# A change to a kernel

A Trainium2 kernel in Tile. Each change is traced through the code before it is run; then its result is given, and at the end why.

## The inputs

From the reference program:

~~~python
D_MODEL = 1024
BATCH = 1
SEQ = 256
DEPTH = 2
CHUNK = 64
Q_BLOCK = 128
NORM_EPS = 1e-6
POOL_WIDTH = D_MODEL // 4
POOL_GROUPS = 4
POOL_GROUP_DIM = POOL_WIDTH // POOL_GROUPS
POOL_WINDOWS = (2, 4, 8, 16)
CONV_WIDTH = D_MODEL // 4
CONV_K = 3
SGU_WIDTH = D_MODEL // 4
SGU_GROUPS = 4
SGU_GROUP_DIM = SGU_WIDTH // SGU_GROUPS
SGU_SEG = 128
DIFF_HEADS = 4
DIFF_QK_DIM = 64
DIFF_V_DIM = 2 * DIFF_QK_DIM
ATTN_WIDTH = DIFF_HEADS * DIFF_V_DIM
REL_BUCKETS = 32
REL_MAX_DIST = 128
N_SOFTMAX_MAPS = 2 * DIFF_HEADS
N_BRANCH = 4
D_FF = 2816
N_EXPERTS = 8
TOP_K = 2
D_FF_EXPERT = 3584
N_DENSE = (DEPTH + 1) // 2
N_MOE = DEPTH // 2
OFF_POOL = 0
OFF_CONV = OFF_POOL + POOL_WIDTH
OFF_SGU = OFF_CONV + 3 * CONV_WIDTH
OFF_ATTN = OFF_SGU + 2 * SGU_WIDTH
OFF_GATE = OFF_ATTN + 3 * ATTN_WIDTH
IN_COLS = OFF_GATE + N_BRANCH * D_MODEL
kernel_name = "hybrid_pool_conv_sgu_diffattn_moe"
~~~

The reference program's inputs, by name, type and shape:

~~~text
x: float32 [1, 256, 1024]
rel_bias: float32 [32, 8]
norm1_g: float32 [2, 1024]
w_in: float32 [2, 1024, 7168]
pool_w: float32 [2, 4, 64, 64]
pool_scale: float32 [2, 256]
conv_w: float32 [2, 3, 256]
sgu_ln_g: float32 [2, 256]
sgu_w: float32 [2, 4, 128, 128]
sgu_b: float32 [2, 4, 128]
q_norm_g: float32 [2, 64]
k_norm_g: float32 [2, 64]
diff_lambda: float32 [2, 4, 64]
subln_g: float32 [2, 128]
w_branch_pool: float32 [2, 256, 1024]
w_branch_conv: float32 [2, 256, 1024]
w_branch_sgu: float32 [2, 256, 1024]
w_branch_attn: float32 [2, 512, 1024]
w_out: float32 [2, 1024, 1024]
norm2_g: float32 [2, 1024]
ffn_w_gate_up: float32 [1, 1024, 5632]
ffn_w_down: float32 [1, 2816, 1024]
router_w: float32 [1, 1024, 8]
moe_w_gate_up: float32 [1, 8, 1024, 7168]
moe_w_down: float32 [1, 8, 3584, 1024]
~~~

## The kernel

This version passes the check below. Parts that the changes do not touch are left out, as marked.

~~~python
import math
from contextlib import ExitStack
import numpy as np
import concourse.bass as bass
import concourse.tile as tile
from concourse import mybir
from concourse._compat import with_exitstack
F32 = mybir.dt.float32
F32R = mybir.dt.float32r
I32 = mybir.dt.int32
U32 = mybir.dt.uint32
AF = mybir.ActivationFunctionType
OP = mybir.AluOpType
AX = mybir.AxisListType
S = 256
D = 1024
KT = 8
HEADS = 4
OFF_POOL, OFF_CONV, OFF_SGU, OFF_ATTN, OFF_GATE = 0, 256, 1024, 1536, 3072
IN_COLS = 7168
D_FF = 2816
FE = 3584
# ... lines 23 to 29 stand in the diff
RAW_MORE = 3
AHEAD = 4
HL_BUFS = 6
@with_exitstack
def trunk(ctx: ExitStack, tc: tile.TileContext, x, rel_bias, norm1_g, w_in, pool_w, pool_scale,
          conv_w, sgu_ln_g, sgu_w, sgu_b, q_norm_g, k_norm_g, diff_lambda, subln_g,
          w_branch_pool, w_branch_conv, w_branch_sgu, w_branch_attn, w_out, norm2_g,
          ffn_w_gate_up, ffn_w_down, router_w, moe_w_gate_up, moe_w_down,
          c_bucket, c_count, out):
    nc = tc.nc
    mm = nc.tensor.matmul
    V = nc.vector
    A = nc.scalar
    const = ctx.enter_context(tc.tile_pool(name="const", bufs=1))
    rawp = ctx.enter_context(tc.tile_pool(name="raw", bufs=RAW_BUFS))
    hlp = ctx.enter_context(tc.tile_pool(name="hl", bufs=HL_BUFS))
    psm = ctx.enter_context(tc.tile_pool(name="psm", bufs=4, space=bass.MemoryType.PSUM))
    dram = ctx.enter_context(tc.tile_pool(name="scratch", bufs=1, space=bass.MemoryType.DRAM))
    ctx.enter_context(tc.manual_schedule())
    def cols(w, c0):
        return (w[:, c0:c0 + 256].rearrange("(k p) c -> p k c", p=128), (8, 256))
    def rows(w, r0):
        return (w[r0:r0 + 256, :].rearrange("(k p) c -> p k c", p=128), (2, 1024))
    def wide(w, half, c0):
        return (w[half * 512:half * 512 + 512, c0:c0 + 512].rearrange("(k p) c -> p k c", p=128), (4, 512))
    blocks = []
    for l in range(2):
        def gates(b):
            return [cols(w_in[l], OFF_GATE + b * D + 256 * i) for i in range(4)]
        def projection(w):
            return [rows(w[l], 256 * i) for i in range(w.shape[1] // 256)]
        def branch(b, w):
            g = gates(b)
            return g[:1] + projection(w) + g[1:]
        blocks += [cols(w_in[l], OFF_ATTN + 256 * i) for i in range(5)]
        blocks += [cols(w_in[l], OFF_POOL), cols(w_in[l], OFF_ATTN + 256 * 5)]
        blocks += [cols(w_in[l], OFF_CONV + 256 * i) for i in range(3)]
        blocks += branch(0, w_branch_pool)
        blocks += [cols(w_in[l], OFF_SGU + 256), cols(w_in[l], OFF_SGU)]
        blocks += branch(1, w_branch_conv) + branch(2, w_branch_sgu) + branch(3, w_branch_attn)
        blocks += projection(w_out)
        if l == 0:
            n = D_FF // 256
            for j in range(n + 1):
                if j < n:
                    blocks += [cols(ffn_w_gate_up[0], 256 * j), cols(ffn_w_gate_up[0], D_FF + 256 * j)]
                if j:
                    blocks += [rows(ffn_w_down[0], 256 * (j - 1))]
    GE = FE // 512
# ... lines 79 to 85 stand in the diff
    def expert_blocks(paired=frozenset()):
        for i in range(NG + 1):
            if i < NG:
                e, j = divmod(i, GE)
                for c0 in (512 * j, FE + 512 * j):
                    blocks.extend(later(wide, moe_w_gate_up, e, half, c0) for half in range(2))
                if e in paired:
                    plain.add(2 * len(blocks) - 3)
            if i:
                e, j = divmod(i - 1, GE)
                if i == NG:
                    blocks.extend(later(wide, moe_w_down, e, j, c0) for c0 in (0, 512))
                else:
                    blocks.extend(later(rows, moe_w_down, e, 512 * j + r0) for r0 in (0, 256))
    dense_blocks = len(blocks)
    more = {}
    expert_blocks(PAIRED)
    pos = {"prep": 0, "use": 0}
    ready = {}
    raw = {}
    fetched = set()
    def fetch(u):
        i, half = divmod(u, 2)
        if u in fetched:
            return
        src, (a, c) = blocks[i]
        if callable(src):
            src = src()
        hs = slice(half * a // 2, (half + 1) * a // 2)
        if half == 0:
            n = (i - dense_blocks) % (RAW_BUFS + RAW_MORE)
            pool = more["p"] if i >= dense_blocks and n >= RAW_BUFS else rawp
            raw[i] = pool.tile([128, a, c], F32, tag="raw", name="raw")
        if i < 2 or i >= len(blocks) - 4:
            fetched.add(u)
            nc.sync.dma_start(raw[i][:, hs], src[:, hs])
        else:
            fetched.update((u, u + 1))
            nc.sync.dma_start(raw[i], src)
    def prep(u, later=None):
        fetch(u)
        i, half = divmod(u, 2)
        a, c = blocks[i][1]
        t = raw[i][:, half * a // 2:(half + 1) * a // 2]
        if u in plain:
            ready[u] = (t, None)
            return
        h = hlp.tile([128, a // 2, c], F32R, tag="h", name="wh")
        lo = hlp.tile([128, a // 2, c], F32R, tag="l", name="wl")
        A.copy(h, t)
        ready[u] = (h, lo)
        def low(E=V):
            E.tensor_sub(lo, t, h.bitcast(F32))
        if later is None:
            low()
        else:
            later.append(low)
    def prep_to(u, later=None):
        while pos["prep"] <= u:
            prep(pos["prep"], later)
            pos["prep"] += 1
    def nxt():
        u = pos["use"]
        pos["use"] += 1
        prep_to(min(u + AHEAD, 2 * len(blocks) - 1))
        return ready.pop(u)
    def mm3(o, lh, ll, rh, rl, start, stop):
        mm(o, lh, rh, start=start, stop=False, skip_group_check=True)
        mm(o, lh, rl, start=False, stop=False, skip_group_check=True)
        mm(o, ll, rh, start=False, stop=stop, skip_group_check=True)
    loaded = {"set": None}
    TANH_SETS = ("exp_and_others", "gelu_and_others", "silu_and_others")
    def act_set(*names):
        if loaded["set"] not in names:
            A.preload_act_table_set(names[0])
            loaded["set"] = names[0]
    LN_EXP = "natural_log_exp_and_others"
    psa = {}
    def bank(tag="mm"):
        return (psm if tag == "mm" else psa["p"]).tile([128, 512], F32, tag=tag, name=tag)
# ... lines 166 to 181 left out
    V.tensor_scalar(ident, jp, 0.0, None, op0=OP.is_equal)
# ... lines 183 to 186 left out
    g2c = cv[:, 24:32]
    dense = ExitStack()
    dw = dense.enter_context(tc.tile_pool(name="dense", bufs=1))
    psa["p"] = dense.enter_context(tc.tile_pool(name="psa", bufs=4, space=bass.MemoryType.PSUM))
# ... lines 191 to 196 left out
    oneh = dw.tile([32, 384], F32, tag="at", name="oneh")
# ... lines 198 to 210 left out
    def rsqrt(name, ss, n, r2=None, first=G, pool=dw):
# ... lines 212 to 216 left out
        first.tensor_scalar(v, ss, 1.0 / n, EPS, op0=OP.mult, op1=OP.add)
        V.tensor_scalar(r.bitcast(I32), v.bitcast(I32), -0.5, float(0x5F3759DF), op0=OP.mult, op1=OP.add)
# ... lines 219 to 227 left out
    def norm_in(b, g):
        for k in (2 * b, 2 * b + 1):
            A.activation(xh[:, k], hT[:, k], AF.Copy, scale=g[:, k:k + 1])
            V.scalar_tensor_tensor(xl[:, k], hT[:, k], g[:, k:k + 1], xh[:, k].bitcast(F32),
                                   op0=OP.mult, op1=OP.subtract)
    def norm_sq(src=None):
        for b in range(4):
            sqs[b] = work(b)
            A.activation(sqs[b], v2(src[b]) if src else hT[:, 2 * b:2 * b + 2], AF.Square)
# ... lines 237 to 240 left out
    def norm_a():
        ps = bank()
# ... lines 243 to 245 left out
        nr["tok"] = rsqrt("n", ps[:, 0:2], D, first=V)
    def norm_b():
        ps = bank()
# ... lines 249 to 251 left out
    def cm_block(ps, mid=None):
        for half in range(2):
# ... lines 254 to 256 left out
            for kk in range(4):
                k = half * 4 + kk
                for n in range(2):
                    c = slice(n * 128, n * 128 + 128)
                    mm3(ps[:, n * S:n * S + S], h[:, kk, c], lo[:, kk, c], xh[:, k], xl[:, k],
                        k == 0 and n == 0, k == KT - 1)
    def tm_block(ps, mid=None):
        for half in range(2):
            first = pos["use"] == 0
# ... lines 266 to 268 left out
            if first:
                ki = [(kk, i, slice(i * 128, i * 128 + 128)) for kk in range(4) for i in range(2)]
                for kk, i, t in ki:
                    mm(ps[:, i * S:i * S + S], xh[:, kk, t], h[:, kk], start=kk == 0 and i == 0, stop=False,
                       skip_group_check=True)
                    mm(ps[:, i * S:i * S + S], xl[:, kk, t], h[:, kk], start=False, stop=False,
                       skip_group_check=True)
                for kk, i, t in ki:
                    mm(ps[:, i * S:i * S + S], xh[:, kk, t], lo[:, kk], start=False, stop=False,
                       skip_group_check=True)
                continue
            for kk in range(4):
                k = half * 4 + kk
                for i in range(2):
                    t = slice(i * 128, i * 128 + 128)
                    mm3(ps[:, i * S:i * S + S], xh[:, k, t], xl[:, k, t], h[:, kk], lo[:, kk],
                        k == 0 and i == 0, k == KT - 1)
    def row_block(accs, yh, yl, k0, first, last, hook=None):
        def part(b, k, w):
            for n in range(2):
                c = slice((2 * b + n) * 128, (2 * b + n + 1) * 128)
                mm3(accs[b][:, n * S:n * S + S], w[0][:, 0, c], w[1][:, 0, c], yh[:, k0 + k], yl[:, k0 + k],
                    first and n == 0 and k == 0, last and k == 1)
# ... lines 292 to 299 left out
        ps = xin[b] = bank("ac")
# ... lines 301 to 304 left out
    def x_split(b):
        src = v2(xin[b])
        for n in range(2):
            A.activation(xh[:, 2 * b + n], src[:, n], AF.Copy, scale=cv[:, 2 * b + n:2 * b + n + 1])
        for n in range(2):
            k = 2 * b + n
            V.scalar_tensor_tensor(xl[:, k], src[:, n], cv[:, k:k + 1], xh[:, k].bitcast(F32),
# ... lines 312 to 316 left out
        ps = bank()
# ... lines 318 to 320 left out
    ps = bank()
# ... lines 322 to 332 left out
    def back(t):
        (part, (step, n)) = t.ap
        return bass.AP(tensor=t.tensor, offset=t.offset + (n - 1) * step, ap=[part, [-step, n]])
    bias = dw.tile([128, 8, 256], F32, name="bias")
    ps = bank()
# ... lines 338 to 345 left out
    def place_bias():
        nc.gpsimd.dma_start(bias, bass.AP(tensor=relb.tensor, offset=relb.offset + 1,
# ... lines 348 to 351 left out
        ps = bank()
        nc.tensor.transpose(ps[:, 0:128], vrow, ident)
        V.tensor_copy(cv[:, 16:128], ps[:, 16:128])
    def token_mix(l, done):
# ... lines 356 to 360 left out
        def loads():
            dl = dw.tile([128, 4, 64], F32, tag="g1", name="dl")
            nc.gpsimd.dma_start(dl, bass.AP(tensor=diff_lambda.tensor, offset=diff_lambda.offset + l * 256,
# ... lines 364 to 366 left out
            pw = dw.tile([128, 2, 128], F32, tag="at", name="pw")
# ... lines 368 to 370 left out
            for s in range(2):
                h = slice(s * 64, s * 64 + 64)
                nc.gpsimd.dma_start(pw[h, :, h], pool_w[l, s:4:2].rearrange("t c d -> c t d"))
                nc.gpsimd.dma_start(sb[h], bass.AP(tensor=sgu_b.tensor, offset=sgu_b.offset + (l * 4 + s) * 128,
                                                   ap=[[0, 64], [256, 2], [1, 128]]))
            nc.gpsimd.dma_start(lg, bass.AP(tensor=sgu_ln_g.tensor, offset=sgu_ln_g.offset + l * 256,
# ... lines 377 to 427 left out
        def qk_flip(b):
            def f():
# ... lines 430 to 437 left out
                else:
                    A.activation(o, v2(ps), AF.Copy, scale=small["kg"])
            return f
        def va_evac(b):
            def f(ps):
                for i in range(2):
                    A.activation(va[:, i, b * 256:b * 256 + 256], ps[:, i * S:i * S + S], AF.Copy,
                                 scale=nr["tok"][:, i:i + 1])
# ... lines 446 to 448 left out
        def att_s(h):
            def f():
# ... lines 451 to 455 left out
                for (a, z), q, n in ((halves[0], slice(128, 256), 256), (halves[1], slice(0, 128), 128)):
                    for m in range(2):
                        r = slice(m * 64, m * 64 + 64)
                        mm(pss[m][:, a:z], qk[0][r, h, q], qk[1][r, h, 0:n], start=True, stop=True)
                for m in range(2):
                    for i, (a, z) in enumerate(halves):
# ... lines 462 to 465 left out
                for m in range(2):
                    for i, (a, z) in enumerate(halves):
# ... lines 468 to 471 left out
        def att_d(h):
            def f():
# ... lines 474 to 476 left out
                for i, (a, z) in enumerate(halves):
                    V.tensor_scalar(e[:, 1, a:z], e[:, 1, a:z], sm[:, 1, i:i + 1], None, op0=OP.mult)
                for i, (a, z) in enumerate(halves):
# ... lines 480 to 483 left out
        def att_t(h):
            def f():
                e = att[h]
                ps = bank()
                for j, c in enumerate((256, 0, 128)):
                    nc.tensor.transpose(ps[:, j * 128:j * 128 + 128], e[:, 0, c:c + 128], ident)
                at = dw.tile([128, 384], F32, tag="at", name="at")
# ... lines 491 to 494 left out
        def att_o(h):
            def f():
# ... lines 497 to 500 left out
                c = slice(h * 128, h * 128 + 128)
# ... lines 502 to 520 left out
        def att_split(p):
            def f():
# ... lines 523 to 530 left out
                A.activation(h, v2(ps), AF.Copy, scale=small["sg"])
# ... lines 532 to 535 left out
        def split(key, src):
            ys[key] = (dw.tile([128, 2, S], F32R, tag="ysh", name="ysh"),
                       dw.tile([128, 2, S], F32R, tag="ysl", name="ysl"))
            A.copy(ys[key][0], src)
            V.tensor_sub(ys[key][1], src, ys[key][0].bitcast(F32))
        def pool_evac(ps):
            for i, n in enumerate(("pa", "p2", "p4")):
# ... lines 543 to 545 left out
        def pool_sums():
            e = 16 + S
            lo, hi = slice(0, 64), slice(64, 128)
            pa, p2, p4 = w["pa"], w["p2"], w["p4"]
            pd = w["pd"] = work(3)
            def take(part, t, src, win):
                V.tensor_mul(pd[part, t, 0:16], src[part, t, 16:32], count[part, t])
                V.scalar_tensor_tensor(pd[part, t, 16:], src[part, t, 32:], 1.0 / win, pa[part, t, 32:],
# ... lines 554 to 563 left out
        def pool_mix():
# ... lines 565 to 567 left out
            for t in range(2):
                A.activation(w["pd"][:, t], ps[:, t * S:t * S + S], AF.Copy, scale=psc[:, t:t + 1])
# ... lines 570 to 595 left out
        def v_evac(ps):
            vn = w["vn"] = work(1)
            act_set("gelu_and_others")
            for i in range(2):
                A.activation(vn[:, i], ps[:, i * S:i * S + S], AF.Gelu, scale=nr["tok"][:, i:i + 1],
# ... lines 601 to 635 left out
        def gate_evac(b, j):
            def f(ps):
# ... lines 638 to 642 left out
                A.activation(g, g, AF.Tanh, scale=0.5)
# ... lines 644 to 681 left out
        for h, i in enumerate((7, 11, 15, 19)):
# ... lines 683 to 686 left out
        for p, t in enumerate(((20, 21, 22), (24, 25, 26))):
# ... lines 688 to 690 left out
        for i in side:
            side[i].sort(key=lambda f: 0 if "att_t" in f.__qualname__ else 1)
# ... lines 693 to 698 left out
        def block(f, kind=cm_block, first=(), last=()):
            ps = bank()
            kind(ps)
            for s in first:
# ... lines 703 to 707 left out
        def gates(b, y):
            for j in range(4):
                block(gate_evac(b, j), first=[lambda: merged_split(0)] if b == 3 and j == 3 else ())
# ... lines 711 to 716 left out
        block(qk_evac(0), tm_block, first=() if l else (lambda: norm_sq(xin),), last=(loads,) if l else ())
        block(qk_evac(1), tm_block, first=() if l else (x_keep,))
# ... lines 719 to 737 left out
    def residual(accs, scale, done):
        def f(b):
            V.scalar_tensor_tensor(hT[:, 2 * b:2 * b + 2], v2(accs[b]), scale, hT[:, 2 * b:2 * b + 2],
# ... lines 741 to 751 left out
    def ffn(done):
# ... lines 753 to 773 left out
        for j in range(n + 1):
            if j < n:
                pg = bank()
                cm_block(pg, (lambda: scaled(*first)) if j == 1 else None)
# ... lines 778 to 783 left out
                else:
                    first = pg, pu
# ... lines 786 to 789 left out
    moe = ctx.enter_context(ExitStack())
    rwg = const.tile([128, KT, NE], F32, name="rwg")
    nc.gpsimd.dma_start(rwg, router_w[0].rearrange("(k p) e -> p k e", p=128))
    V.tensor_mul(rwg, rwg, g2c[:, :, None].to_broadcast([128, KT, NE]))
    iota8 = const.tile([128, NE], F32, name="iota8")
    nc.gpsimd.iota(iota8, pattern=[[1, NE]], base=0, channel_multiplier=0, allow_small_or_imprecise_dtypes=True)
    tri = const.tile([128, 128], F32, name="tri")
    V.tensor_scalar(tri, jp, 0.0, None, op0=OP.is_gt)
    slots = const.tile([128, 128], F32, name="slots")
    nc.gpsimd.iota(slots, pattern=[[1, 128]], base=0, channel_multiplier=0, allow_small_or_imprecise_dtypes=True)
# ... lines 800 to 816 left out
    def tok_hi(half, i):
        c = slice(half * 512, half * 512 + 512)
        A.copy(th[:, i, c], tok[half, i])
    def tok_lo(half, i):
        c = slice(half * 512, half * 512 + 512)
        V.tensor_sub(tl[:, i, c], tok[half, i], th[:, i, c].bitcast(F32))
    def tok_sq(half, i, s):
        A.activation(s.rearrange("p n t -> p (n t)"), tok[half, i], AF.Square, accum_out=ssq[:, half, i:i + 1])
    def routed(b):
        if b:
            logits(b - 1)
        if b == 2:
            to_tokens(0)
        if b == 3:
            for i in range(2):
                tok_hi(0, i)
                tok_lo(0, i)
            for i in range(2):
                tok_sq(0, i, work(i))
    token_mix(1, routed)
    logits(3)
    to_tokens(1)
    for i in range(2):
        tok_hi(1, i)
    for i in (1, 0):
        tok_sq(1, i, work(i))
    h2 = const.tile([128, 2, D], F32, tag="h", name="h2")
    def tok_keep(half, i):
        A.copy(h2[:, i, half * 512:half * 512 + 512], tok[half, i])
    tok_keep(1, 1)
    lg = const.tile([128, 2, NE], F32, name="lg")
    V.tensor_copy(lg, tok["l"][:, 0:16].rearrange("p (i e) -> p i e", i=2))
    top = const.tile([128, 2, 8], F32, name="top")
    idx = const.tile([128, 2, 8], U32, name="idx")
    idf = const.tile([128, 2, 2], F32, name="idf")
    msk = const.tile([128, 2, 2, NE], F32, name="msk")
    M = const.tile([128, 2, NE], F32, name="M")
    for i in range(2):
        V.max(top[:, i], lg[:, i, 0:8])
        V.max_index(idx[:, i], top[:, i], lg[:, i, 0:8])
    V.tensor_copy(idf, idx[:, :, 0:2])
    for i in range(2):
        V.tensor_tensor(msk[:, i], iota8[:, None, :].to_broadcast([128, 2, NE]),
                        idf[:, i, :, None].to_broadcast([128, 2, NE]), op=OP.is_equal)
    V.tensor_add(M, msk[:, :, 0], msk[:, :, 1])
    keep_warm(K1)
    pp = bank()
    mm(pp[:, 0:8], tri, M[:, 0], start=True, stop=False, skip_group_check=True)
    mm(pp[:, 8:16], ones, M[:, 0], start=False, stop=False, skip_group_check=True)
    mm(pp[:, 8:16], tri, M[:, 1], start=False, stop=True, skip_group_check=True)
    posm = const.tile([128, 2, NE], F32, name="posm")
    V.tensor_scalar(posm, M, -4096.0, 4096.0, op0=OP.mult, op1=OP.add)
    V.tensor_add(posm, posm, pp[:, 0:16].rearrange("p (i e) -> p i e", i=2))
    keep_warm(K2)
    dense.close()
    if RAW_MORE:
        more["p"] = moe.enter_context(tc.tile_pool(name="more", bufs=RAW_MORE, reuse_waits="tile"))
    md = moe.enter_context(tc.tile_pool(name="moe", bufs=1, reuse_waits="tile"))
    psy = moe.enter_context(tc.tile_pool(name="psy", bufs=2, space=bass.MemoryType.PSUM))
    sel = {}
    fold = md.tile([128, 64], F32, name="fold")
    def one_hot(p, src, paired=frozenset()):
        s = md.tile([128, 2, 256], F32R, tag="sel", name="sel")
        for i in range(2):
            for a in range(2):
                o, of = s[:, i, a * 128:a * 128 + 128], slots
                if 2 * p + a in paired:
                    o, of = o.rearrange("p (d t) -> p d t", d=2), slots[:, None, 0:64].to_broadcast([128, 2, 64])
                V.tensor_scalar(o, of, src[:, i, 2 * p + a:2 * p + a + 1], None, op0=OP.is_equal)
        return s
    XH, XL, mixed = {}, {}, {}
    def gather_tiles(p, paired=frozenset()):
        XH[p] = md.tile([128, KT, 256], F32R, tag="gxh", name="gxh")
        places = [e for e in (2 * p, 2 * p + 1) if e not in paired]
        if len(places) < 2:
            mixed[p] = md.tile([128, 2, KT, 128], F32R, tag="gxl", name="gxl")
            for e in places:
                XL[e] = mixed[p][:, 0]
        else:
            mixed.pop(p, None)
            XL[p, 2] = md.tile([128, KT, 256], F32R, tag="gxl", name="gxl")
            for a in range(2):
                XL[2 * p + a] = XL[p, 2][:, :, a * 128:a * 128 + 128]
    def gather(p):
# ... lines 901 to 907 stand in the diff
            k = 2 * kk + n
            c = slice(k * 128, k * 128 + 128)
            o = ps[:, n * 256:n * 256 + 256]
            for i in range(2):
                mm(o, th[:, i, c], s[:, i], start=(n == 0 and i == 0), stop=False, skip_group_check=True)
# ... lines 913 to 919 stand in the diff
            if not paired & {2 * p, 2 * p + 1}:
# ... lines 921 to 927 stand in the diff
                                       XH[p][:, k, c].bitcast(F32), op0=OP.mult, op1=OP.subtract)
    st = md.tile([128, 2, 2], F32, name="st")
    tab = md.tile([128, 2, NE, 2], F32, name="tab")
    sel[0] = one_hot(0, posm)
    for i in range(2):
        tok_lo(1, i)
    G.tensor_sub(st[:, 0], top[:, :, 1], top[:, :, 0])
# ... lines 935 to 941 stand in the diff
    V.reciprocal(st[:, 1], st[:, 1])
    V.tensor_mul(st[:, 0], st[:, 0], st[:, 1])
    for i in range(2):
        V.tensor_scalar(msk[:, i, 0], msk[:, i, 0], st[:, 1, i:i + 1], None, op0=OP.mult)
        V.scalar_tensor_tensor(tab[:, i, :, 1], msk[:, i, 1], st[:, 0, i:i + 1], msk[:, i, 0],
                               op0=OP.mult, op1=OP.add)
        G.tensor_copy(tab[:, i, :, 0], r[:, i:i + 1].to_broadcast([128, NE]))
    prep_to(pos["use"] + HL_BUFS - 1)
    for half, i in ((0, 0), (0, 1), (1, 0)):
# ... lines 951 to 960 stand in the diff
            for i in range(2):
                mm(ps[:, 2 * a:2 * a + 2], sf[:, i, a * 128:a * 128 + 128], tab[:, i, 2 * p + a],
                   start=(a == 0 and i == 0), stop=(i == 1), skip_group_check=True)
        V.tensor_copy(rw, ps[:, 0:4].rearrange("p (a c) -> p a c", a=2))
        for a in range(2):
            slot_rw[2 * p + a] = rw[:, a]
    def pair_flip(p):
        sf = sel[p].bitcast(F32)
        ps = psy.tile([128, 512], F32, tag="tr", name="tr")
        for a in range(2):
            for i in range(2):
                nc.tensor.transpose(ps[:, a * 256 + i * 128:a * 256 + i * 128 + 128],
                                    sf[:, i, a * 128:a * 128 + 128], ident)
        t = md.tile([128, 2, 256], F32R, tag="selt", name="selt")
        A.copy(t, ps.rearrange("p (a t) -> p a t", a=2))
        for a in range(2):
            ST[2 * p + a] = t[:, a]
    most = md.tile([128, 1], F32, name="most")
    mosti = md.tile([128, 1], I32, name="mosti")
    posp = md.tile([128, 2, NE], F32, name="posp")
    tabp = md.tile([128, 2, NE, 2], F32, name="tabp")
    tabs = [tab, tabp]
# ... lines 983 to 989 stand in the diff
        key = md.tile([128, NE], F32, name="key")
        rank = md.tile([128, n], F32, name="rank")
        R = md.tile([128, n, n], F32, name="R")
# ... lines 993 to 1027 stand in the diff
        p, a = divmod(e, 2)
        xa = slice(a * 128, a * 128 + 128)
        res = []
        for w in range(2):
            ps = bank()
            for part in range(4):
                h, lo = nxt()
                if w == 0 and part == 1:
                    do_split()
                if w and part == 2:
                    tr = fold_half(0, res.pop())
                for kk in range(2):
                    k = part * 2 + kk
                    if lo is None:
                        mm(ps, XH[p][:, k, xa].bitcast(F32), h[:, kk], start=False, stop=False, skip_group_check=True)
                        continue
                    mm(ps, XH[p][:, k, xa], h[:, kk], start=k == 0, stop=False, skip_group_check=True)
                    mm(ps, XH[p][:, k, xa], lo[:, kk], start=False, stop=k == KT - 1, skip_group_check=True)
            t = md.tile([128, 512], F32, tag="ta", name="tg")
            A.activation(t, ps, AF.Copy, scale=slot_rw[e][:, 0:1])
            res.append(t)
        return tr, res[0]
    def fold_half(w, t, ps=None):
        ps = psy.tile([128, 512], F32, tag="tr", name="tr") if ps is None else ps
        for j in range(4):
            mm(ps[:, w * 256 + j * 64:w * 256 + j * 64 + 64], t[:, j * 128:j * 128 + 128], fold,
               start=True, stop=True)
        return ps
    def flip_act2(gu, tag):
        ps = fold_half(1, gu[1], gu[0])
        t = gu[1][:, 0:256].rearrange("p (j t) -> p j t", j=4)
        v = ps.rearrange("p (w j t) -> p w j t", w=2, j=4)
        act_set("silu_and_others")
        A.activation(t, v[:, 0], AF.Silu)
        V.tensor_mul(t, v[:, 1], t)
        ab = md.tile([128, 4, 128], F32R, tag=tag, name="a") if isinstance(tag, str) else tag
        def split_act():
            A.copy(ab[:, :, 0:64], t)
            V.tensor_sub(ab[:, :, 64:128], t, ab[:, :, 0:64].bitcast(F32))
        todo.append(split_act)
        return ab, None
    todo = []
    def do_split():
        while todo:
            todo.pop()()
    def up(e, hooks={}, hold=False):
        p, a = divmod(e, 2)
        xa = slice(a * 128, a * 128 + 128)
        res = []
        tg = {}
        def gate():
            tg[0] = md.tile([128, 512], F32, tag="yh" if hold else "ta", name="ta")
            act_set("silu_and_others")
            A.activation(tg[0], res[0], AF.Silu, scale=slot_rw[e][:, 0:1])
        def act():
            V.scalar_tensor_tensor(tg[0], res[1], slot_rw[e][:, 0:1], tg[0], op0=OP.mult, op1=OP.mult)
            return tg[0]
        for w in range(2):
            ps = bank()
            res.append(ps)
            for part in range(4):
                h, lo = nxt()
                if 4 * w + part in hooks:
                    hooks[4 * w + part]()
                if w == 0 and part == 1:
                    do_split()
                for kk in range(2):
                    k = part * 2 + kk
                    mm3(ps, XH[p][:, k, xa], XL[e][:, k], h[:, kk], lo[:, kk], k == 0, k == KT - 1)
            if w == 0 and not hold:
                gate()
        if hold:
            return lambda: (gate(), act())[1]
        return act()
    def flip_act(ta, tags=("ah", "al")):
        ps = psy.tile([128, 512], F32, tag="tr", name="tr")
        for j in range(4):
            nc.tensor.transpose(ps[:, j * 128:j * 128 + 128], ta[:, j * 128:j * 128 + 128], ident)
        ah, al = (md.tile([128, 4, 128], F32R, tag=t, name="a") for t in tags)
        A.copy(ah, ps.rearrange("p (j t) -> p j t", j=4))
        V.tensor_sub(al, ps.rearrange("p (j t) -> p j t", j=4), ah.bitcast(F32))
        return ah, al
    def down(e, j, ah, al, hooks, early=()):
        if j == 0:
            yacc[e] = [psy.tile([128, 512], F32, tag=f"y{n}", name="y", bufs=1) for n in range(2)]
        def product(o, f, wh, wl, start, stop):
            if al is None:
                mm(o, ah[:, f], wh, start=start, stop=False, skip_group_check=True)
                mm(o, ah[:, f], wl, start=False, stop=stop, skip_group_check=True)
            else:
                mm3(o, ah[:, f], al[:, f], wh, wl, start, stop)
        if e == NE - 1 and j == GE - 1:
            for n in range(2):
                for f in (0, 2):
                    h, lo = nxt()
                    for k in range(2):
                        product(yacc[e][n], f + k, h[:, k], lo[:, k], False, f + k == 3)
                y_out(e, n)
            for n in range(2):
                finish(n)
            return
        for f in range(4):
            if f in hooks and f in early:
                hooks.pop(f)()
            h, lo = nxt()
            if f in hooks:
                hooks[f]()
            for n in range(2):
                c = slice(n * 512, n * 512 + 512)
                product(yacc[e][n], f, h[:, 0, c], lo[:, 0, c], j == 0 and f == 0, j == GE - 1 and f == 3)
    YS = {}
    def y_out(e, n):
        if n == 0:
            YS[e] = (md.tile([128, D], F32R, tag="yh", name="yh"), md.tile([128, D], F32R, tag="yl", name="yl"))
        w = slot_rw[e][:, 1:2]
        yh, yl = YS[e]
        if e == NE - 1 and n:
            YS["f"] = md.tile([128, 512], F32, tag="ta", name="yf")
            A.activation(YS["f"], yacc[e][n], AF.Copy, scale=w)
            return
        c = slice(n * 512, n * 512 + 512)
        A.activation(yh[:, c], yacc[e][n], AF.Copy, scale=w)
        V.scalar_tensor_tensor(yl[:, c], yacc[e][n], w, yh[:, c].bitcast(F32), op0=OP.mult, op1=OP.subtract)
    def scatter(e, part, ps=None):
        yh, yl = YS[e]
        n, i = divmod(part, 2)
        c = slice(n * 512, n * 512 + 512)
        ps = psy.tile([128, 512], F32, tag="tr", name="tr") if ps is None else ps
        if e == NE - 1 and n:
            mm(ps, ST[e][:, i * 128:i * 128 + 128].bitcast(F32), YS["f"], start=True, stop=True)
        else:
            mm(ps, ST[e][:, i * 128:i * 128 + 128], yh[:, c], start=True, stop=False)
            mm(ps, ST[e][:, i * 128:i * 128 + 128], yl[:, c], start=False, stop=True)
        V.tensor_add(h2[:, i, c], h2[:, i, c], ps)
    o2 = out[0].rearrange("(i p) d -> p i d", p=128)
    def finish(n):
        c = slice(n * 512, n * 512 + 512)
        for i in range(2):
            scatter(NE - 1, 2 * n + i, bank())
            (A if i else nc.sync).dma_start(o2[:, i, c], h2[:, i, c])
# ... lines 1168 to 1177 stand in the diff
            e, j = divmod(i, GE)
            hooks = {}
            if i == 0:
# ... lines 1181 to 1187 stand in the diff
                ta = up(e, {2: meta, 6: flip0})
            elif i < NG:
                ta = up2(e) if e in paired else up(e)
# ... lines 1191 to 1198 stand in the diff
                        sel[p] = one_hot(p, src, paired)
                    if j == 5:
                        pair_meta(p)
                    if j == GE - 1:
                        gather_tiles(p, paired)
                        gather_part(p, 0, paired)
                        gather_part(p, 1, paired)
                        hooks = {1: lambda: gather_part(p, 2, paired), 3: lambda: gather_part(p, 3, paired)}
# ... lines 1207 to 1214 stand in the diff
                    def last_flip():
                        acts[i] = flip(i, ta, True)
                        do_split()
                    hooks[1 if e in paired else 2] = last_flip
                down(e1, j1, *acts.pop(i - 1), hooks, (1,) if i == NG - 1 and e in paired else ())
                if i < NG - 1:
                    acts[i] = flip(i, ta)
                if j1 == GE - 1 and e1 < NE - 1:
                    for n in range(2):
                        y_out(e1, n)
    experts(posp, PAIRED)
    over = nc.values_load(mosti[0:1, 0:1], min_val=0, max_val=S + 64)
    with tc.If(over > 128):
        expert_blocks()
        pos2 = md.tile([128, 2, NE], F32, name="pos2")
# ... lines 1230 to 1236 stand in the diff
    moe.close()
_INS = ['x', 'rel_bias', 'norm1_g', 'w_in', 'pool_w', 'pool_scale', 'conv_w', 'sgu_ln_g', 'sgu_w', 'sgu_b',
        'q_norm_g', 'k_norm_g', 'diff_lambda', 'subln_g', 'w_branch_pool', 'w_branch_conv', 'w_branch_sgu',
        'w_branch_attn', 'w_out', 'norm2_g', 'ffn_w_gate_up', 'ffn_w_down', 'router_w', 'moe_w_gate_up',
        'moe_w_down']
_OUTS = [((1, 256, 1024), 'float32')]
def _shape_constants():
    edges = (8, 12, 16, 23, 32, 46, 64, 91)
    bucket = np.zeros((32, 384), np.float32)
    for c in range(383):
        rel = c - 255
        n = abs(rel)
        b = n if n < 8 else 7 + sum(n >= x for x in edges)
        bucket[b + (16 if rel > 0 else 0), c] = 1.0
    count = np.zeros((128, 2, 16), np.float32)
    for t in range(2):
        for s in range(2):
            w = 2 << (2 * t + s)
            count[s * 64:s * 64 + 64, t] = np.float32(1.0) / np.minimum(np.arange(16) + 1, w).astype(np.float32)
    return {'c_bucket': bucket, 'c_count': count}
def kernel(**inputs):
    import concourse.bacc as _bacc
    from concourse.bass_utils import run_bass_kernel_spmd as _run
    nc = _bacc.Bacc("TRN2", target_bir_lowering=False, num_devices=1)
    given = {n: inputs[n] for n in _INS}
    given.update(_shape_constants())
    arrays, args = {}, []
    for name, a in given.items():
        a = np.ascontiguousarray(a)
        arrays[f"in_{name}_dram"] = a
        args.append(nc.dram_tensor(f"in_{name}_dram", a.shape, mybir.dt.from_np(a.dtype), kind="ExternalInput").ap())
    for i, (shape, dtype) in enumerate(_OUTS):
        args.append(nc.dram_tensor(f"out_{i}_dram", shape, mybir.dt.from_np(np.dtype(dtype)),
                                   kind="ExternalOutput").ap())
    with tile.TileContext(nc) as tc:
        trunk(tc, *args)
    r = _run(nc, [arrays], core_ids=[0])
    return r.results[0]["out_0_dram"]
~~~

## The check

Each version is built for the chip and then run in the instruction-level simulator with its race detector on. The run must end, and the outputs must be finite and agree with the reference within bounds. A version can fail by a data race, a semaphore race, a deadlock, NaN or inf, wrong values, a read of memory that it has not written, or a refusal by the build. The simulator fills memory that was never written with NaN and refuses most reads of bytes that still belong to an earlier tile. Tile gives a tile its slot at its first write; tiles of one tag take their slots in the order in which the code first writes them, while other ready work may be reordered; a deadlock over slots is found when the kernel is built. The race detector takes semaphore waits and drains, with what follows from them, as order. Queue order serves between TensorE's matmuls and transposes, except in the row-tile case below; on another engine it does not order a compute instruction's write after an earlier compute instruction's read, whatever the distance. It also counts as data races, when nothing orders them, two engines on one PSUM bank and 32-partition quadrant, reads included; two matmuls from different row tiles of one tiling mode into one bank and quadrant; and two Pool instructions in which different Q7 cores both read or both write the same 16 partitions, the cores being counted from each operand's start partition. A wait on an engine's compute instruction covers its earlier compute instructions. Most reads of SBUF or PSUM bytes last written under another tensor's name are refused, padding included.

## Change 1, to the kernel above

~~~diff
--- before.py
+++ after.py
@@ -23,7 +23,7 @@
 NE = 8
 EPS = 1e-6
 NEG = -1e30
-PAIRED = frozenset((2, 4, 7))
+PAIRED = frozenset((1, 3, 5, 7))
 RAW_BUFS = 9
 K1 = 4
 K2 = 5
@@ -79,7 +79,7 @@
     NG = NE * GE
     place = {}
     def of_place(w, e):
-        return w[0, e] if e < 2 else w[0, bass.ds(place[e], 1)].rearrange("o r c -> (o r) c")
+        return w[0, e] if e < 1 else w[0, bass.ds(place[e], 1)].rearrange("o r c -> (o r) c")
     def later(kind, w, e, *where):
         return (lambda: kind(of_place(w, e), *where)[0], kind(w[0, 0], *where)[1])
     plain = set()
@@ -901,7 +901,7 @@
         gather_tiles(p)
         for kk in range(4):
             gather_part(p, kk)
-    def gather_part(p, kk, paired=frozenset()):
+    def gather_part(p, kk, paired=frozenset(), which=(0, 1)):
         s = sel[p]
         ps = bank()
         for n in range(2):
@@ -913,7 +913,8 @@
                 mm(o, tl[:, i, c], s[:, i], start=False, stop=(i == 1), skip_group_check=True)
         for n in range(2):
             k = 2 * kk + n
-            A.activation(XH[p][:, k], ps[:, n * 256:n * 256 + 256], AF.Copy, scale=g2c[:, k:k + 1])
+            c = slice(which[0] * 128, which[-1] * 128 + 128)
+            A.activation(XH[p][:, k, c], ps[:, n * 256:n * 256 + 256][:, c], AF.Copy, scale=g2c[:, k:k + 1])
         for n in range(2):
             k = 2 * kk + n
             o = ps[:, n * 256:n * 256 + 256]
@@ -921,7 +922,7 @@
                 V.scalar_tensor_tensor(XL[p, 2][:, k], o, g2c[:, k:k + 1], XH[p][:, k].bitcast(F32),
                                        op0=OP.mult, op1=OP.subtract)
                 continue
-            for a in range(2):
+            for a in which:
                 two = 2 * p + a in paired
                 c = slice(a * 128 + 64 * two, a * 128 + 128)
                 V.scalar_tensor_tensor(XH[p][:, k, c] if two else XL[2 * p + a][:, k], o[:, c], g2c[:, k:k + 1],
@@ -935,7 +936,9 @@
     G.tensor_add(ssq[:, 0], ssq[:, 0], ssq[:, 1])
     r = rsqrt("t", ssq[:, 0], D, pool=md)
     G.tensor_mul(st[:, 0], st[:, 0], r)
-    gather(0)
+    gather_tiles(0, PAIRED)
+    for kk in range(4):
+        gather_part(0, kk, PAIRED, (0,))
     act_set("exp_and_others", LN_EXP)
     A.activation(st[:, 0], st[:, 0], AF.Exp)
     V.tensor_scalar(st[:, 1], st[:, 0], 1.0, None, op0=OP.add)
@@ -951,10 +954,10 @@
         tok_keep(half, i)
     slot_rw = {}
     ST = {}
-    def pair_meta(p):
+    def pair_meta(p, ordered=True):
         s = sel[p]
         sf = s.bitcast(F32)
-        tab = tabs[p > 0]
+        tab = tabs[ordered]
         ps = psy.tile([128, 512], F32, tag="tr", name="tr")
         rw = md.tile([128, 2, 2], F32, tag="rw", name="rw", bufs=2)
         for a in range(2):
@@ -983,7 +986,7 @@
     spare = md.tile([128, NE], F32, name="spare")
     ranki = md.tile([128, NE], I32, name="ranki")
     def order_experts():
-        n = NE - 2
+        n = NE - 1
         pc = psy.tile([128, 512], F32, tag="tr", name="tr")
         mm(pc[:, 0:8], ones, M[:, 0], start=True, stop=False)
         mm(pc[:, 0:8], ones, M[:, 1], start=False, stop=True)
@@ -993,35 +996,35 @@
         t = md.tile([128, n, n], F32, name="Rt")
         V.tensor_add(fold, ident[:, 0:64], ident[:, 64:128])
         V.scalar_tensor_tensor(key, pc[:, 0:8], 8.0, iota8, op0=OP.mult, op1=OP.subtract)
-        k = key[:, 2:]
+        k = key[:, 1:]
         V.tensor_tensor(t, k[:, None, :].to_broadcast([128, n, n]), k[:, :, None].to_broadcast([128, n, n]),
                         op=OP.is_gt)
         V.tensor_reduce(rank, t, axis=AX.X, op=OP.add)
-        for r, e in enumerate(sorted(range(2, NE), key=lambda e: e in PAIRED)):
-            V.tensor_scalar(R[:, e - 2], rank, float(r), None, op0=OP.is_equal)
+        for r, e in enumerate(sorted(range(1, NE), key=lambda e: e in PAIRED)):
+            V.tensor_scalar(R[:, e - 1], rank, float(r), None, op0=OP.is_equal)
         def ordered(out, src):
             V.tensor_tensor(t, R, src[:, None, :].to_broadcast([128, n, n]), op=OP.mult)
             V.tensor_reduce(out, t, axis=AX.X, op=OP.add)
+        ordered(key[:, 1:], iota8[:, 1:])
+        V.tensor_copy(ranki[:, 1:], key[:, 1:])
         yield
-        ordered(key[:, 2:], iota8[:, 2:])
-        V.tensor_copy(ranki[:, 2:], key[:, 2:])
-        V.tensor_copy(spare[:, 0:2], pc[:, 0:2])
-        ordered(spare[:, 2:], pc[:, 2:8])
+        V.tensor_copy(spare[:, 0:1], pc[:, 0:1])
+        ordered(spare[:, 1:], pc[:, 1:8])
         for e in PAIRED:
             V.tensor_scalar(spare[:, e:e + 1], spare[:, e:e + 1], 64.0, None, op0=OP.add)
         V.tensor_reduce(most, spare, axis=AX.X, op=OP.max)
         V.tensor_copy(mosti, most)
         yield
-        V.tensor_copy(posp[:, :, 0:2], posm[:, :, 0:2])
+        V.tensor_copy(posp[:, :, 0:1], posm[:, :, 0:1])
         V.tensor_copy(tabp, tab)
         for i in range(2):
-            ordered(posp[:, i, 2:], posm[:, i, 2:])
+            ordered(posp[:, i, 1:], posm[:, i, 1:])
         yield
         for i in range(2):
-            ordered(tabp[:, i, 2:, 1], tab[:, i, 2:, 1])
+            ordered(tabp[:, i, 1:, 1], tab[:, i, 1:, 1])
     def places():
-        for e in range(2, NE):
-            place[e] = nc.values_load(ranki[0:1, e:e + 1], engines=(mybir.EngineType.SP,), min_val=2, max_val=NE - 1)
+        for e in range(1, NE):
+            place[e] = nc.values_load(ranki[0:1, e:e + 1], engines=(mybir.EngineType.SP,), min_val=1, max_val=NE - 1)
     acts = {}
     yacc = {}
     def up2(e):
@@ -1168,10 +1171,9 @@
     def experts(src, paired):
         first = src is posp
         steps = None
-        mixed.clear()
         def flip(i, ta, last=False):
             if i // GE in paired:
-                p = i // GE // 2
+                p = max(mixed)
                 return flip_act2(ta, "ah" if i % 2 == 0 else mixed[p][:, 1, 0:4])
             return flip_act(ta, ("gxh", "gxl") if last else ("ah", "al"))
         for i in range(NG + 1):
@@ -1181,7 +1183,7 @@
                 hold = up(e, {}, True)
             elif i == 1:
                 def meta():
-                    pair_meta(0)
+                    pair_meta(0, not first)
                     acts["t"] = hold()
                 def flip0():
                     acts[0] = flip_act(acts["t"])
@@ -1191,8 +1193,14 @@
             if i < NG:
                 if 1 <= j <= 4 and e:
                     scatter(e - 1, j - 1)
-                if e % 2 == 0 and j == 5:
+                if e % 2 == 0 and j == 5 and (e or not first):
                     pair_flip(e // 2)
+                if i == 6 and first:
+                    pair_flip(0)
+                    pair_meta(0)
+                    for kk in range(2):
+                        gather_part(0, kk, paired, (1,))
+                    hooks = {1: lambda: gather_part(0, 2, paired, (1,)), 3: lambda: gather_part(0, 3, paired, (1,))}
                 if e % 2 == 1 and e + 1 < NE:
                     p = e // 2 + 1
                     if j == 2:
@@ -1207,8 +1215,9 @@
             if 2 <= i < 6 and first:
                 steps = steps or order_experts()
                 next(steps, None)
-            if i == 6 and first:
+            if i == 5 and first:
                 places()
+                sel[0] = one_hot(0, src, paired)
             if i:
                 e1, j1 = divmod(i - 1, GE)
                 if i == NG - 1:
@@ -1230,7 +1239,6 @@
         V.tensor_scalar(pos2, posp, -128.0, None, op0=OP.add)
         for e in PAIRED:
             V.tensor_scalar(pos2[:, :, e:e + 1], posp[:, :, e:e + 1], -64.0, None, op0=OP.add)
-        tabs[0] = tabp
         sel[0] = one_hot(0, pos2)
         gather(0)
         experts(pos2, frozenset())
~~~

### Trace

1. Hunks in order.
   - `PAIRED` becomes {1,3,5,7}.
   - `of_place` is dynamic from expert 1.
   - `gather_part` gains `which`, narrowing the `XH` and `XL` column writes.
   - Setup gathers only half 0, through `gather_tiles(0, PAIRED)`.
   - `pair_meta` selects `tabs[ordered]`.
   - `order_experts` uses n=7, moves the `ranki` write before the first yield, and slices from 1.
   - `places` loads seven values, with minimum 1.
   - `mixed.clear()` goes, and `flip` uses `max(mixed)`.
   - `meta` passes `not first`.
   - Pass one moves `pair_flip(0)`, a second `pair_meta(0)` and half 1's gather to i=6.
   - `places` and a new `sel[0]` come at i=5.
   - `tabs[0] = tabp` goes.

2. Roles. `sorted(range(1, NE), key=lambda e: e in PAIRED)` gives 2,4,6,1,3,5,7 for r=0..6. `rank` counts larger keys, so the four least loaded of seven experts go to the paired places. `R[:, e - 1]` fills rows 0..6 of `[128, 7, 7]`, each before any `ordered`. The keys `8*count - iota` are distinct, so R is a permutation. `rank` is finished before `ordered(key[:, 1:], iota8[:, 1:])` overwrites the view `k`. `ranki[:, 1:]` holds 1..7, inside the stated bounds.

3. Is `place[1]` set before its first fetch? Each i from 1 to 55 takes 8 up units and 4 down units. With AHEAD=4, the up units of i=6 (0..7) reach unit 11, still a down unit of that iteration. The first down unit (8) reaches unit 12, the first unit of expert 1. `places()` runs at i=5, before that. `ranki` is written on VectorE at i=2, and its inputs do not need any SP transfer issued after the load. The SP queue therefore cannot wait on itself.

4. Generator timing. Segment one runs at i=2, two at i=3, three (`posp`, the `tabp` copy) at i=4, and four (ordered `tabp` weights) at i=5. `pc` is still read at i=3. Only one `tr` tile, that of flip 2, is taken between, and with two buffers it has the other slot while `pc` keeps its own. `spare` column 0 plus 1..7, and `posp` column 0 plus 1..7, cover every column. The product with `pc` has a single PSUM tensor input, which the Trainium skill's PSUM page allows.

5. Initial gather. `places=[0]`, so `mixed[0]` is the `gxl` tile `[128,2,8,128]`, 2048 floats per partition as before, and `XL[0]` is its first half. With `which=(0,)`, c=0:128. ScalarE writes `XH[0][:, k, 0:128]`, and `paired & {0,1}` is nonempty, so VectorE writes `XL[0][:, k]` from `o[:, 0:128]`. This covers all eight k. `up(0)` reads only `xa`=0:128 of `XH` and `XL[0]`. Does anything read columns 128:256 early? Outside the gather itself, `up2(1)` at i=7 is the first reader.

6. The late half. At i=5 `one_hot(0, posp, paired)` takes the single `sel` slot. The old tile's readers, the setup gather and `meta` at i=1, were issued earlier, so its release is reachable. Half a=1 gets two copies of slots 0..63. At i=6, parts 0 and 1 run before the down pass, and hooks 1 and 3 run parts 2 and 3 within it. Each writes `XH[0][:, k, 128:256]`, then VectorE replaces 192:256 by product minus high part, reading and writing the same elements. All eight k are written before i=7. The odd-expert branch does not run at e=0, so it does not replace these hooks.

7. Metadata. At i=1 `not first` is False, so `tabs[0]` is `tab`, finished at setup. At i=6 the default picks `tabp`, complete since i=5. Expert 0's column and its one-hot are unchanged, so replacing `slot_rw[0]` before `y_out(0)` at i=7 gives the same values. The `rw` tiles come at i=1, 6, 12 and 26 with two buffers. The third reuses a tile last read by i=6. The fourth reuses one whose last reader is `y_out(1)` at i=14. No live scale is lost.

8. Flip buffers. `mixed` is {0} for i=7..12, so odd i write `mixed[0][:, 1, 0:4]`. At i=13 `gather_tiles(1)` adds key 1. Could it take the slot from a pending activation? `acts[11]`, the last in tile 0, is consumed by the down pass of i=12, and `acts[12]` is in `ah`. `flip(13)` then writes `mixed[1][:, 1]`, apart from `XL[2]`, which is `[:, 0]`. The same holds at i=27 and 41. At expert 7, key 3 is used. This is why `i//GE//2` had to go: it would name the released tile at i=13.

9. Leaving a paired expert: the split of `acts[13]` is queued, and `up(2)` calls `do_split()` at w=0, part 1, before `gate()` takes `ta`. Entering one: i=7 starts with `todo` empty, and `fold` was written at i=2. `up2` holds a `tr` bank until the flip. Between them comes at most one scatter (j 1..4) or one `pair_meta` (j 5), so two `tr` banks suffice.

10. Plain units: `2*len(blocks)-3` is the second half of the first up block, w=1 part 1 in `up2`. This branch has `start=False` and handles `lo is None`. All paired experts use `up2`, so plain units never reach `up`.

11. Scatter. `pair_flip(0)` at i=6 uses the new `sel[0]`. The next `one_hot` is under e=1, so the readers up to i=6 precede it. `ST[0]` is read at i=8..11 and `ST[1]` at i=15..18, and `pair_flip(1)` reuses `selt` at i=19. The hi and lo rows of expert 1 sum through the duplicated one-hot. The counts match.

12. Fallback. Four smaller experts make `over > 128` more likely. For paired experts `spare` adds 64, so more than 64 tokens triggers it. The second pass uses `posp - 64` for them, and the fourth smallest count of at most 512 assignments is at most 128, below the 192 covered. `first` is False, so `meta` uses `tabp` and e=0, j=5 calls `pair_flip(0)`. `gather(0)` uses both halves and unpaired `gxl`. Stale `mixed` keys are unread with an empty paired set. The 336 blocks are a multiple of 12, so the raw rotation stays aligned.

13. Growth is two 7×7 tables against 6×6, about a hundred bytes. The new slices keep operands element-aligned and engines legal, and no Pool instruction is added.

14. Weighed: no fault was found. The riskiest new access is `up2(1)` reading `XH[0][:, k, 128:256]` at i=7, closed by the two direct parts at i=6 and hooks 1 and 3. The early dynamic fetch is closed by `places()` at i=5. The remaining doubt lies in left-out lines and the more likely fallback. The forecast is a pass.

Verdict before the run: it passes the check (chance of passing: 83 in 100).

### Result

The version passed the check.

## Why change 1 passed

A near version deadlocked:

~~~text
DeadlockException: Deadlock detected!
Tile gxl_10050 (needed by I-10062, InstTensorScalarPtr from kernel.py::928) is waiting for a slot of tag 'gxl' (without tag= or offset=, a tile's tag is its name) of pool 'moe' (bufs=1); all of that tag's slots are held by gxl_7958.
Tile mm_10153 (needed by I-10160, InstMatmult from kernel.py::153) is waiting for a slot of tag 'mm' (without tag= or offset=, a tile's tag is its name) of pool 'psm' (bufs=4); all of that tag's slots are held by mm_10051, mm_10066, mm_10095, mm_10128.
[cut]
~~~

From that version to this one:

~~~diff
--- before.py
+++ after.py
@@ -1174,5 +1174,5 @@
         def flip(i, ta, last=False):
             if i // GE in paired:
-                p = i // GE // 2
+                p = max(mixed)
                 return flip_act2(ta, "ah" if i % 2 == 0 else mixed[p][:, 1, 0:4])
             return flip_act(ta, ("gxh", "gxl") if last else ("ah", "al"))
~~~

The easiest place to break was the change of `gxl` tile at i=13 (`GE`=7, so e=1, j=6). `gather_tiles(1, ...)` asks for the one `gxl` slot there, and `flip(13, ta)` is called later in the same pass. With `p = max(mixed)`, `mixed` already holds key 1. The activation therefore goes to `mixed[1][:, 1, 0:4]`, beside `XL[2]` at `[:, 0]`. The old tile's last users are the split and down pass of `acts[11]`, which are earlier.

The near version has `p = i // GE // 2`, which gives 0. `split_act` for 13, run by `do_split()` inside `up(2)`, and the down pass at i=14 would still use `mixed[0]`. The message says the new `gxl` tile waits for a slot "held by gxl_7958", likely `mixed[0]`. The waiting instruction is the gather's `V.scalar_tensor_tensor`. The four held `mm` banks are likely the four gather parts, and `mm_10153` likely the first bank of `up(2)`, ahead of that split.

The rule comes from the code's `bufs=1` and from the message: a slot is held until the old tile's last access. In the earlier kernel `PAIRED` was 2, 4, 7. No paired expert's flip followed a gather for the next pair, so the old formula was safe.

On a chip. No chip run of this version is shown, and a pass in the simulator leaves that open.

The trace in hindsight. The forecast was right. Step 8 decided it, by running i=13 and naming the old formula as the danger.

Its words "would name the released tile" are false. The message shows the old tile still held, because the later flip keeps it in use. The outcome is a slot deadlock, which the step did not state.

The other counts recompute: unit 12 is first prepared during the down pass of i=6, there are 336 blocks, and the bound 4c ≤ 512 gives 128. Step 7's list of `rw` tiles is incomplete: besides i=1, 6, 12 and 26, `pair_meta(3)` takes a fifth at i=40 (e=5, j=5). It reuses the tile of i=12, whose last reader is `y_out(3)` at i=28, so the conclusion stands. Step 3 asserted without quoted lines that no later SP transfer feeds `ranki`. The pass settles that, and the `tr` and `mm` slot doubts at build. Whether the fallback branch ran is not shown.

To carry over. When a change makes an expert write scratch inside a single-buffered gather tile, list at each tile change which dictionary key later flips and deferred splits will use. Under `tc.manual_schedule()` and with one slot, an access to the old tile placed behind work on its engine that waits for the new one is a slot deadlock.
